# A change to a kernel

A Trainium2 kernel in Tile. Each change is traced through the code before it is run; then its result is given, and at the end why.

## The inputs

From the reference program:

~~~python
D_MODEL = 2048
BATCH = 1
SEQ = 256
DEPTH = 2
MEM_LEN = 256
HEAD_DIM = 128
MIX_W = D_MODEL
MEM_HEADS = 4
MEM_W = MEM_HEADS * HEAD_DIM
POOL_W = MIX_W - MEM_W
POOL_WINDOWS = (2, 4, 8, 16)
POOL_GROUPS = len(POOL_WINDOWS)
POOL_GC = POOL_W // POOL_GROUPS
NSA_W = MIX_W - MEM_W
NSA_HEADS = NSA_W // HEAD_DIM
NSA_KV_HEADS = 4
NSA_GROUP = NSA_HEADS // NSA_KV_HEADS
NSA_KV_W = NSA_KV_HEADS * HEAD_DIM
CMP_LEN = 32
CMP_STRIDE = 16
CMP_HID = 256
SEL_LEN = 64
SEL_TOPK = 16
WINDOW = 512
Q_CHUNK = 32
ROT_DIM = HEAD_DIM // 4
ROPE_THETA = 500000.0
NORM_EPS = 1e-6
FORCE_SCORE = 1e4
NEG_INF = -1e30
kernel_name = "yoco_pool_nsa_memory_hybrid"
_drawn_inputs = setup_inputs
def setup_inputs(seed: int = 0) -> dict:
    key = jax.random.key(seed)
    ks = jax.random.split(key, 20)
    n_a = DEPTH // 2
    n_b = DEPTH - n_a
    f32 = jnp.float32
    def w(k, shape, fan_in):
        return jax.random.normal(k, shape, f32) * (fan_in ** -0.5)
    def gain(k, shape):
        return 1.0 + 0.05 * jax.random.normal(k, shape, f32)
    x = jax.random.normal(ks[0], (BATCH, SEQ, D_MODEL), f32)
    mem = jax.random.normal(ks[1], (BATCH, MEM_LEN, D_MODEL), f32)
    offs = jax.random.randint(ks[2], (BATCH, 1), 0, 1024, dtype=jnp.int32)
    positions = (offs + jnp.arange(SEQ, dtype=jnp.int32)[None, :]).astype(jnp.int32)
    b_in_w = 2 * NSA_W + 3 * NSA_HEADS + 2 * MEM_W
    return {
        "x": x,
        "mem": mem,
        "positions": positions,
        "norm_g": gain(ks[3], (DEPTH, D_MODEL)),
        "mem_norm_g": gain(ks[4], (DEPTH, D_MODEL)),
        "w_mem_kv": w(ks[5], (DEPTH, D_MODEL, 2 * MEM_W), D_MODEL),
        "w_out": w(ks[6], (DEPTH, MIX_W, D_MODEL), MIX_W),
        "a_w_in": w(ks[7], (n_a, D_MODEL, 2 * POOL_W + 2 * MEM_W), D_MODEL),
        "a_w_pool": w(ks[8], (n_a, POOL_GROUPS, POOL_GC, POOL_GC), POOL_GC),
        "a_pool_scale": gain(ks[9], (n_a, POOL_W)),
        "b_w_in": w(ks[10], (n_b, D_MODEL, b_in_w), D_MODEL),
        "kv_norm_g": gain(ks[11], (D_MODEL,)),
        "w_kv": w(ks[12], (D_MODEL, 6 * NSA_KV_W), D_MODEL),
        "cmp_pe": 0.1 * jax.random.normal(ks[13], (2, CMP_LEN, HEAD_DIM), f32),
        "cmp_w1": w(ks[14], (2, CMP_LEN * HEAD_DIM, CMP_HID), CMP_LEN * HEAD_DIM),
        "cmp_w2": w(ks[15], (2, CMP_HID, HEAD_DIM), CMP_HID),
        "final_g": gain(ks[16], (D_MODEL,)),
    }
def setup_inputs(seed=0):
    import zlib
    import numpy as np
    out = dict(_drawn_inputs(seed))
    spreads = {}
    factors = {'mem_norm_g': 8.0, 'kv_norm_g': 8.0, 'cmp_pe': 4.576}
    for name, (base, spread) in spreads.items():
        noise = np.random.default_rng([zlib.crc32(name.encode()), seed]).standard_normal(out[name].shape)
        drawn = base * np.exp(spread * noise) if base else spread * noise
        out[name] = __import__('jax').numpy.asarray(drawn.astype(out[name].dtype))
    for name, factor in factors.items():
        out[name] = (out[name] * factor).astype(out[name].dtype)
    return out
~~~

## The kernel

This version passes the check below.

~~~python
import math
from collections import deque
import numpy as np
import concourse.bass as bass
import concourse.tile as tile
from concourse import mybir
from concourse._compat import with_exitstack
F32 = mybir.dt.float32
F32R = mybir.dt.float32r
BF16 = mybir.dt.bfloat16
I32 = mybir.dt.int32
AF = mybir.ActivationFunctionType
ALU = mybir.AluOpType
AX = mybir.AxisListType
PSUM = bass.MemoryType.PSUM
DRAM = bass.MemoryType.DRAM
P = 128
S = 256
D = 2048
KT = D // P
HD = 128
SCALE = HD ** -0.5
EPS = 1e-6
NEG = -2.0 ** 100
POOL_WINDOWS = (2, 4, 8, 16)
NCMP = 15
MAGIC = 12582912.0
C_BT = 0
BT_W = 144 + 128
C_M1 = C_BT + 4 * BT_W
C_MC = C_M1 + 256
C_RV = C_MC + 32
C_INV = C_RV + 2
C_N = C_INV + 16
def const_array():
    c = np.zeros((P, C_N), np.float32)
    t = np.arange(S)
    for gi, win in enumerate(POOL_WINDOWS):
        s_ = np.arange(S)[:, None]
        b = ((s_ <= t) & (s_ > t - win)) / np.minimum(t + 1, win) - (s_ == t)
        o = C_BT + gi * BT_W
        c[:, o:o + 144] = b[:128, :144]
        c[:, o + 144:o + BT_W] = b[128:, 128:]
    p = np.arange(P)[:, None]
    c[:, C_M1:C_M1 + 256] = np.where(np.arange(256)[None, :] <= p + 128, 0.0, NEG)
    n = np.arange(16)[None, :]
    for a in range(2):
        ok = (n < NCMP) & (16 * n + 31 <= p + 128 * a)
        c[:, C_MC + 16 * a:C_MC + 16 * a + 16] = np.where(ok, 0.0, NEG)
        c[:, C_RV + a] = (p[:, 0] + 128 * a) >= 31
    c[:, C_INV:C_INV + 16] = (500000.0 ** (-np.arange(16, dtype=np.float64) * 2.0 / 32)).astype(np.float32)[None, :]
    return c
def first_array(inputs):
    rows = [np.asarray(inputs[n]).reshape(-1, P) for n in ("mem_norm_g", "norm_g", "kv_norm_g", "a_pool_scale", "cmp_pe")]
    return np.ascontiguousarray(np.concatenate([np.eye(P, dtype=np.float32)] + [r.T for r in rows], axis=1))
@with_exitstack
def tile_trunk(ctx, tc, x, mem, xt, memt, positions, w_mem_kv, w_out, a_w_in, a_w_pool, b_w_in, w_kv, cmp_w1, cmp_w2,
               final_g, first, consts, out):
    nc = tc.nc
    V, A, G, T = nc.vector, nc.scalar, nc.gpsimd, nc.tensor
    def pool(name, bufs, **kw):
        return ctx.enter_context(tc.tile_pool(name=name, bufs=bufs, **kw))
    cp = pool("cp", 1)
    big = pool("big", 2)
    wr = pool("wr", 4)
    wsp = pool("wsp", 4)
    kvp = pool("kvp", 1)
    wk = pool("wk", 2)
    sm = pool("sm", 4)
    pj = pool("pj", 4, space=PSUM)
    ms = pool("ms", 3, space=PSUM)
    ot = pool("ot", 1, space=PSUM)
    dr = pool("dr", 1, space=DRAM)
    def f32(ap):
        return ap.bitcast(F32)
    bg = deque()
    def pump():
        while bg:
            try:
                return next(bg[0])
            except StopIteration:
                bg.popleft()
    def flush(upto=None):
        while bg and (upto is None or upto in bg):
            pump()
    def later(gen):
        bg.append(gen)
        return gen
    def natural():
        return wk.tile([P, 2, 512], F32, name="nat", tag="nat", bufs=3)
    def pst(name):
        return ms.tile([P, 512], F32, name=name, tag="ms")
    def qpair():
        return [wk.tile([P, S], F32R, name=f"q{i}", tag="q", bufs=6) for i in range(2)]
    def split_scaled(hi, lo, src, scale):
        A.activation(hi, src, AF.Copy, scale=scale)
        V.scalar_tensor_tensor(lo, src, scale, f32(hi), op0=ALU.mult, op1=ALU.subtract)
    def split(hi, lo, src):
        A.copy(hi, src)
        V.tensor_tensor(out=lo, in0=src, in1=f32(hi), op=ALU.subtract)
    def mm3(o, s, m, start, stop, **kw):
        T.matmul(o, s[0], m[1], start=start, stop=False, **kw)
        T.matmul(o, s[0], m[0], start=False, stop=False, **kw)
        T.matmul(o, s[1], m[0], start=False, stop=stop, **kw)
    def wload(src, gain=None, dst=None, parts=1):
        a, n = src.shape[1], src.shape[2]
        raw = wr.tile([P, 1024], F32, name="raw")[:, 0:a * n].rearrange("p (a n) -> p a n", n=n)
        for i in range(parts):
            i_ = slice(i * a // parts, (i + 1) * a // parts)
            nc.sync.dma_start(raw[:, i_, :], src[:, i_, :])
        wh, wl = dst or [wsp.tile([P, 1024], F32R, name=z)[:, 0:a * n].rearrange("p (a n) -> p a n", n=n)
                         for z in ("wh", "wl")]
        if gain is None:
            split(wh, wl, raw)
        else:
            for i in range(a):
                split_scaled(wh[:, i, :], wl[:, i, :], raw[:, i, :], gain[:, i:i + 1])
        return wh, wl
    def project(w, c0, nw, xs, gain=None, groups=None, pp=None, done=True, pre=None):
        wv = w.rearrange("(kt p) n -> p kt n", p=P)
        fresh = pp is None
        if fresh:
            pp = [pj.tile([P, 512], F32, name=f"pp{s}", tag="pp")[:, 0:nw] for s in range(2)]
        groups = list(range(KT // 2)) if groups is None else groups
        for i, kg in enumerate(groups):
            if pre:
                pre(kg)
            wt = wload(wv[:, 2 * kg:2 * kg + 2, c0:c0 + nw], gain[:, 2 * kg:2 * kg + 2] if gain is not None else None, parts=2 if pre and kg == 0 else 1)
            for a in range(2):
                k = 2 * kg + a
                first = fresh and i == 0 and a == 0
                last = done and i == len(groups) - 1 and a == 1
                for s in range(2):
                    r = slice(s * P, (s + 1) * P)
                    mm3(pp[s], [z[:, r] for z in xs[k]], [z[:, a, :] for z in wt], first, last)
            pump()
        return pp
    def rstd_of(ss, name):
        n = ss.shape[1]
        v = cp.tile([P, n], F32, name=name + "_v")
        V.reduce_sum(v, ss, axis=AX.X)
        V.tensor_scalar(v, v, 1.0 / D, EPS, op0=ALU.mult, op1=ALU.add)
        r = cp.tile([P, n], F32, name=name)
        G.tensor_tensor(out=r, in0=v, in1=mhalf.to_broadcast([P, n]), op=ALU.pow)
        return r
    def big_pair(name):
        h = big.tile([P, KT, S], F32R, name=name + "h", tag="bigh")
        l = big.tile([P, KT, S], F32R, name=name + "l", tag="bigl")
        return [(h[:, k, :], l[:, k, :]) for k in range(KT)]
    def square_sum(src, acc):
        jk = wk.tile([P, 512], BF16, name="sqj", tag="sqj", bufs=1)[:, 0:src.shape[1]]
        A.activation(jk, src, AF.Square, accum_out=acc)
    def two_T(nat, k0, dst, gain=None):
        ps = pst("psT").rearrange("p (a s) -> p a s", s=S)
        n = len(dst)
        for a in range(n):
            for t in range(2):
                T.transpose(ps[:, a, t * P:(t + 1) * P], nat[:, t, (k0 + a) * P:(k0 + a + 1) * P], ident)
        for a in range(n):
            if gain is None:
                split(*dst[a], ps[:, a, :])
            else:
                split_scaled(*dst[a], ps[:, a, :], gain[:, a:a + 1])
    def rows_scaled(pp, r, nw):
        nat = natural()
        for t in range(2):
            A.activation(nat[:, t, 0:nw], pp[t][:, 0:nw], AF.Copy, scale=r[:, t:t + 1])
        return nat
    def silu_gate(pp, r, nw):
        gn = natural()
        for t in range(2):
            A.activation(gn[:, t, 0:nw], pp[t], AF.Silu, scale=r[:, t:t + 1])
        return gn
    def values(pp, r, vv):
        for t in range(2):
            split_scaled(vv[0][:, t, :], vv[1][:, t, :], pp[t], r[:, t:t + 1])
    def keys_T(nat, hi, lo):
        for h0 in (0, 2):
            ps = pst("psH").rearrange("p (a s) -> p a s", s=S)
            for a in range(2):
                for t in range(2):
                    T.transpose(ps[:, a, t * P:(t + 1) * P], nat[:, t, (h0 + a) * P:(h0 + a + 1) * P], ident)
            split(hi[:, h0:h0 + 2], lo[:, h0:h0 + 2], ps.rearrange("p a (t m) -> p a t m", m=P))
            yield
    def q_T(nat, h):
        ps = pst("psQ")[:, 0:S]
        for t in range(2):
            T.transpose(ps[:, t * P:(t + 1) * P], nat[:, t, h * P:(h + 1) * P], ident)
        q = qpair()
        split(q[0], q[1], ps)
        return q
    def gate_T(gn, h):
        ps = pst("psG")[:, 0:S]
        for t in range(2):
            T.transpose(ps[:, t * P:(t + 1) * P], gn[:, t, h * P:(h + 1) * P], ident)
        gt = wk.tile([P, S], F32, name="gt", tag="gt", bufs=4)
        A.copy(gt, ps)
        return gt
    def gated_out(o, gt, yh, yl):
        y = wk.tile([P, S], F32, name="yf", tag="yf", bufs=2)
        V.tensor_tensor(out=y, in0=o, in1=gt, op=ALU.mult)
        A.copy(yh, y)
        G.tensor_tensor(out=yl, in0=y, in1=f32(yh), op=ALU.subtract)
    def mem_attention(qn, gn, kT, vv, ys):
        qs, gt, pms = {}, {}, {}
        def scores(h):
            sc = pst("scm").rearrange("p (t m) -> p t m", m=S)
            for t in range(2):
                r = slice(t * P, (t + 1) * P)
                mm3(sc[:, t, :], [z[:, r] for z in qs[h]], [z[:, h, :] for z in kT], True, True)
            mx = sm.tile([P, 2], F32, name="mmx")
            V.reduce_max(mx, sc, axis=AX.X)
            V.tensor_scalar(mx, mx, -SCALE, None, op0=ALU.mult)
            pm = wk.tile([P, 800], F32, name="pm", tag="pm", bufs=2)[:, 0:512].rearrange("p (t m) -> p t m", m=S)
            su = sm.tile([P, 2], F32, name="msu")
            for t in range(2):
                A.activation(pm[:, t, :], sc[:, t, :], AF.Exp, bias=mx[:, t:t + 1], scale=SCALE,
                             accum_out=su[:, t:t + 1])
            V.reciprocal(su, su)
            for t in range(2):
                V.tensor_scalar(pm[:, t, :], pm[:, t, :], su[:, t:t + 1], None, op0=ALU.mult)
            pms[h] = pm
        def transposed(h):
            ps = pst("ptm").rearrange("p (a s) -> p a s", s=S)
            for m in range(2):
                for t in range(2):
                    T.transpose(ps[:, m, t * P:(t + 1) * P], pms[h][:, t, m * P:(m + 1) * P], ident)
            pt = [wk.tile([P, 2, S], F32R, name=f"pA{i}", tag=f"pA{i}") for i in range(2)]
            split(*pt, ps)
            pms[h] = pt
        def outs(h):
            o = ot.tile([P, 512], F32, name="o_m", tag="ot")[:, 0:S]
            for m in range(2):
                mm3(o, [z[:, m, h * HD:(h + 1) * HD] for z in vv], [z[:, m, :] for z in pms[h]], m == 0, m == 1)
            gated_out(o, gt[h], *ys[h])
        qs[0] = q_T(qn, 0)
        yield
        for i in range(5):
            if i < 4:
                scores(i)
                yield
            if i + 1 < 4:
                qs[i + 1] = q_T(qn, i + 1)
            if i < 4:
                gt[i] = gate_T(gn, i)
                yield
            if i:
                transposed(i - 1)
                yield
                outs(i - 1)
                yield
    fst = cp.tile([P, 128 + 156], F32, name="fst")
    nc.scalar.dma_start(fst, first)
    ident, cols = fst[:, 0:128], fst[:, 128:]
    memg = [cols[:, 0:16], cols[:, 16:32]]
    ng = [cols[:, 32:48], cols[:, 48:64]]
    kvg = cols[:, 64:80]
    psc = cols[:, 80:92]
    pecol = [cols[:, 92:124], cols[:, 124:156]]
    cst = cp.tile([P, C_N], F32, name="cst")
    mask1 = cst[:, C_M1:C_M1 + 256]
    mask0 = cst[:, C_M1 + 128:C_M1 + 256]
    invf = cst[:, C_INV:C_INV + 16]
    mhalf = cp.tile([P, 1], F32, name="mhalf")
    G.memset(mhalf, -0.5)
    posi = cp.tile([P, 3], I32, name="posi")
    G.memset(posi, 0)
    wz = wk.tile([P, 512], BF16, name="wz", tag="sqj", bufs=1)
    V.memset(wz, 0.0)
    wo = ot.tile([P, 512], F32, name="wo", tag="ot")
    for i in range(11):
        T.matmul(wo, wz[:, 0:128], wz, start=i == 0, stop=i == 10)
    trig = cp.tile([P, 3, 2, 32], F32, name="trig")
    def rotary_tables():
        nc.sync.dma_start(cst, consts)
        nc.sync.dma_start(posi[:, 0:2], positions.rearrange("o (t p) -> p (o t)", p=P))
        for g in range(4):
            nc.sync.dma_start(posi[16 * g:16 * g + NCMP, 2:3],
                              positions[0, 31:31 + 16 * NCMP - 15:16].rearrange("(n o) -> n o", o=1))
        yield
        yield
        posf = cp.tile([P, 3], F32, name="posf")
        V.tensor_copy(posf, posi)
        ang = wk.tile([P, 48], F32, name="ang", tag="rp1", bufs=1)
        kk = wk.tile([P, 48], F32, name="kk", tag="rp2", bufs=1)
        for a in range(3):
            V.tensor_scalar(ang[:, 16 * a:16 * a + 16], invf, posf[:, a:a + 1], None, op0=ALU.mult)
        V.tensor_scalar(kk, ang, 1.0 / (2 * math.pi), MAGIC, op0=ALU.mult, op1=ALU.add)
        V.tensor_scalar(kk, kk, -MAGIC, None, op0=ALU.add)
        yield
        rem = 2 * math.pi
        for bits in (5, 14, 22, None):
            piece = rem if bits is None else math.floor(rem * 2 ** bits) / 2 ** bits
            rem -= piece
            V.scalar_tensor_tensor(ang, kk, -piece, ang, op0=ALU.mult, op1=ALU.add)
        V.tensor_scalar(ang, ang, 3.1415925, -3.1415925, op0=ALU.min, op1=ALU.max)
        yield
        angv = ang.rearrange("p (a j) -> p a j", j=16)
        sn = cp.tile([P, 3, 16], F32, name="sn")
        A.activation(sn, angv, AF.Sin)
        hs = cp.tile([P, 3, 16], F32, name="hs")
        A.activation(hs, angv, AF.Sin, scale=0.5)
        V.tensor_tensor(out=hs, in0=hs, in1=hs, op=ALU.mult)
        V.tensor_scalar(trig[:, :, 0, 0:16], hs, -2.0, 1.0, op0=ALU.mult, op1=ALU.add)
        V.tensor_scalar(trig[:, :, 0, 16:32], hs, -2.0, 1.0, op0=ALU.mult, op1=ALU.add)
        V.tensor_scalar(trig[:, :, 1, 0:16], sn, -1.0, None, op0=ALU.mult)
        V.tensor_copy(trig[:, :, 1, 16:32], sn)
        yield
    def rope(v, h, a0, na, np_=P):
        cb = trig[:np_, a0:a0 + na, 0, :].unsqueeze(2).to_broadcast([np_, na, h, 32])
        sl = trig[:np_, a0:a0 + na, 1, 0:16].unsqueeze(2).to_broadcast([np_, na, h, 16])
        sh = trig[:np_, a0:a0 + na, 1, 16:32].unsqueeze(2).to_broadcast([np_, na, h, 16])
        t1 = wk.tile([P, 2, 4, 32], F32, name="rp1", tag="rp1", bufs=1)[:np_, 0:na, 0:h, :]
        t2 = wk.tile([P, 2, 4, 32], F32, name="rp2", tag="rp2", bufs=1)[:np_, 0:na, 0:h, :]
        V.tensor_tensor(out=t1, in0=v[:, :, :, 0:32], in1=cb, op=ALU.mult)
        V.tensor_tensor(out=t2[:, :, :, 0:16], in0=v[:, :, :, 16:32], in1=sl, op=ALU.mult)
        V.tensor_tensor(out=t2[:, :, :, 16:32], in0=v[:, :, :, 0:16], in1=sh, op=ALU.mult)
        V.tensor_tensor(out=v[:, :, :, 0:32], in0=t1, in1=t2, op=ALU.add)
    def heads(nat, n):
        return nat[:, :, 0:n * HD].rearrange("p t (h d) -> p t h d", d=HD)
    memT = big_pair("mt")
    mv = mem[0].rearrange("(t p) d -> p t d", p=P)
    mss = cp.tile([P, 2, 4], F32, name="mss")
    def split_T(src, c, n, dst, gain=None):
        rt = natural().rearrange("p t n -> p (t n)")[:, 0:n * S].rearrange("p (k s) -> p k s", s=S)
        nc.sync.dma_start(rt, src[:, c:c + n, :])
        for i in range(n):
            if gain is None:
                split(*dst[c + i], rt[:, i, :])
            else:
                split_scaled(*dst[c + i], rt[:, i, :], gain[:, c + i:c + i + 1])
    def pre_mem(kg):
        split_T(memt, 2 * kg, 2, memT)
    def squares(src, acc):
        for c in range(4):
            xn = natural()
            nc.sync.dma_start(xn, src[:, :, c * 512:(c + 1) * 512])
            yield
            for t in range(2):
                square_sum(xn[:, t, :], acc[:, t, c:c + 1])
            yield
    kT0 = kvp.tile([P, 2, 4, S], F32R, name="ak", tag="ak")
    v0 = kvp.tile([P, 2, 2, 512], F32R, name="av", tag="av")
    kT0, v0 = [kT0[:, i] for i in range(2)], [v0[:, i] for i in range(2)]
    pp = project(w_mem_kv[0], 0, 512, memT, memg[0], pre=pre_mem)
    sq = later(squares(mv, mss))
    p1 = project(w_mem_kv[0], 512, 512, memT, memg[0])
    flush(sq)
    rm = rstd_of(mss, "rm")
    later(keys_T(rows_scaled(pp, rm, 512), *[z.rearrange("p h (t m) -> p h t m", m=P) for z in kT0]))
    x0 = big_pair("x0")
    xv = x[0].rearrange("(t p) d -> p t d", p=P)
    xss = cp.tile([P, 2, 4], F32, name="xss")
    def x_parts():
        for c in range(0, KT, 4):
            split_T(xt, c, 4, x0, ng[0])
            yield
    values(p1, rm, v0)
    later(rotary_tables())
    later(x_parts())
    later(squares(xv, xss))
    kT1 = kvp.tile([P, 2, 4, S], F32R, name="bk", tag="bk")
    v1 = kvp.tile([P, 2, 2, 512], F32R, name="bv", tag="bv")
    kT1, v1 = [kT1[:, i] for i in range(2)], [v1[:, i] for i in range(2)]
    pp = project(w_mem_kv[1], 0, 512, memT, memg[1])
    later(keys_T(rows_scaled(pp, rm, 512), *[z.rearrange("p h (t m) -> p h t m", m=P) for z in kT1]))
    pp = project(w_mem_kv[1], 512, 512, memT, memg[1])
    values(pp, rm, v1)
    flush()
    rx = rstd_of(xss, "rx")
    y0 = big_pair("y0")
    qn = rows_scaled(project(a_w_in[0], 3072, 512, x0), rx, 512)
    gn = silu_gate(project(a_w_in[0], 3584, 512, x0), rx, 512)
    later(mem_attention(qn, gn, kT0, v0, y0[12:]))
    def pooled(g, un, ds_, wps):
        bt = cst[:, C_BT + g * BT_W:C_BT + (g + 1) * BT_W]
        wpv = a_w_pool[0, g].rearrange("(a p) n -> p a n", p=P)
        for c in range(3):
            pool_, tags = (kvp, ("vc0", "vc1")) if c == 2 else (wk, ("pB0", "pB1"))
            dst = [pool_.tile([P, 512], F32R, name=f"wp{i}", tag=tags[i])[:, 0:384]
                   .rearrange("p (a n) -> p a n", n=384) for i in range(2)]
            wps.append(wload(wpv[:, c:c + 1, :], dst=dst))
            ps = pst("pool")[:, 0:S]
            c_ = slice(c * P, (c + 1) * P)
            T.matmul(ps[:, 0:144], un[:, 0, c_], bt[:, 0:144], start=True, stop=False, skip_group_check=True)
            T.matmul(ps[:, 128:256], un[:, 1, c_], bt[:, 144:272], start=False, stop=True, skip_group_check=True)
            d = qpair()
            split(d[0], d[1], ps)
            ds_.append(d)
            yield
    def mixed(g, sg, ds_, wps):
        for t in range(2):
            ps = pst("mix")[:, 0:384]
            r = slice(t * P, (t + 1) * P)
            for c in range(3):
                mm3(ps, [z[:, r] for z in ds_[c]], [z[:, 0, :] for z in wps[c]], c == 0, c == 2)
            V.tensor_tensor(out=sg[:, t, 0:384], in0=ps, in1=sg[:, t, 0:384], op=ALU.mult)
            yield
        for c0, n in ((0, 2), (2, 1)):
            k = 3 * g + c0
            two_T(sg, c0, y0[k:k + n], psc[:, k:k + n])
            yield
    for g in range(4):
        un = rows_scaled(project(a_w_in[0], 384 * g, 384, x0), rx, 384)
        if g == 0:
            flush()
        ds_, wps = [], []
        pl = later(pooled(g, un, ds_, wps))
        sg = silu_gate(project(a_w_in[0], 1536 + 384 * g, 384, x0), rx, 384)
        flush(pl)
        mx_ = later(mixed(g, sg, ds_, wps))
    h1d = dr.tile([S, D], F32, name="h1d")
    h1v = h1d.rearrange("(t p) d -> p t d", p=P)
    ov = out[0].rearrange("(t p) d -> p t d", p=P)
    h1 = big_pair("h1")
    ss1 = cp.tile([P, 2, 4], F32, name="ss1")
    def h1_T(xr, c):
        yield
        for j in range(2):
            k = 4 * c + 2 * j
            two_T(xr, 2 * j, h1[k:k + 2])
            yield
    for c in range(4):
        n_ = slice(c * 512, (c + 1) * 512)
        if c == 0:
            pp = project(w_out[0], 0, 512, y0, groups=[6, 7, 0, 1, 2, 3], done=False)
            flush()
            pp = project(w_out[0], 0, 512, y0, groups=[4, 5], pp=pp)
        else:
            pp = project(w_out[0], c * 512, 512, y0)
        xr = natural()
        nc.sync.dma_start(xr, xv[:, :, n_])
        for t in range(2):
            V.tensor_tensor(out=xr[:, t, :], in0=pp[t], in1=xr[:, t, :], op=ALU.add)
            square_sum(xr[:, t, :], ss1[:, t, c:c + 1])
        nc.gpsimd.dma_start(h1v[:, :, n_], xr)
        later(h1_T(xr, c))
    bw = b_w_in[0]
    pp = project(bw, 3108, 512, h1, ng[1], groups=[0, 1, 2, 3, 4, 5], done=False)
    flush()
    pp = project(bw, 3108, 512, h1, ng[1], groups=[6, 7], pp=pp)
    r1 = rstd_of(ss1, "r1")
    nr1 = cp.tile([P, 2], F32, name="nr1")
    V.tensor_scalar(nr1, r1, -1.0, None, op0=ALU.mult)
    y1 = big_pair("y1")
    qn = rows_scaled(pp, r1, 512)
    gn = silu_gate(project(bw, 3620, 512, h1, ng[1]), r1, 512)
    later(mem_attention(qn, gn, kT1, v1, y1[12:]))
    kcn = kvp.tile([64, 128], F32, name="kcn")
    vs = kvp.tile([P, 2, 2, 512], F32R, name="vs", tag="ak")
    vw = kvp.tile([P, 2, 2, 512], F32R, name="vw", tag="av")
    vs, vw = [vs[:, i] for i in range(2)], [vw[:, i] for i in range(2)]
    vc = [kvp.tile([P, 4, HD], F32R, name=f"vc{i}", tag=f"vc{i}") for i in range(2)]
    def compress(idx, nat):
        zs = [kvp.tile([P, 32, 4, 16], F32R, name=f"z{i}", tag=("bk", "bv")[i]) for i in range(2)]
        pe = pecol[idx]
        for g in range(4):
            z = wk.tile([P, 800], F32, name="z", tag="pm", bufs=2)[:, 0:512].rearrange("p (l n) -> p l n", n=16)
            ps = pst("psC")[:, 0:S]
            for t in range(2):
                T.transpose(ps[:, t * P:(t + 1) * P], nat[:, t, g * P:(g + 1) * P], ident)
            G.memset(z[:, 16:32, 15:16], 0.0)
            pv = ps.rearrange("p (n l) -> p l n", l=16)
            V.tensor_tensor(out=z[:, 0:16, :], in0=pv, in1=pe[:, 0:16].unsqueeze(2).to_broadcast([P, 16, 16]), op=ALU.add)
            V.tensor_tensor(out=z[:, 16:32, 0:15], in0=pv[:, :, 1:16],
                            in1=pe[:, 16:32].unsqueeze(2).to_broadcast([P, 16, 15]), op=ALU.add)
            split(zs[0][:, :, g, :], zs[1][:, :, g, :], z)
            yield
        yield
        w1 = cmp_w1[idx].rearrange("(l p) n -> p l n", p=P)
        hp = ot.tile([P, 512], F32, name="hp", tag="ot")[0:64, 0:256]
        for lg in range(8):
            wt = wload(w1[:, 4 * lg:4 * lg + 4, :])
            for a in range(4):
                l = 4 * lg + a
                mm3(hp, [z[:, l, :, :] for z in zs], [z[:, a, :] for z in wt], l == 0, l == 31)
            yield
        hn = wk.tile([64, 256], F32, name="hn", tag="pm", bufs=2)
        A.activation(hn, hp, AF.Silu)
        yield
        ps = pst("hT")[:, 0:128].rearrange("p (a n) -> p a n", n=64)
        for a in range(2):
            T.transpose(ps[:, a, :], hn[:, a * P:(a + 1) * P], ident[:64, :64])
        hh = [z[:, 0:128].rearrange("p (a n) -> p a n", n=64) for z in qpair()]
        split(*hh, ps)
        w2 = wload(cmp_w2[idx].rearrange("(a p) n -> p a n", p=P))
        yield
        if idx == 0:
            o = ot.tile([P, 512], F32, name="kco", tag="ot")[0:64, 0:128]
            for a in range(2):
                mm3(o, [z[:, a, :] for z in hh], [z[:, a, :] for z in w2], a == 0, a == 1)
            V.tensor_copy(kcn, o)
            rope(kcn.unsqueeze(1).unsqueeze(1), 1, 2, 1, 64)
        else:
            o = ot.tile([P, 512], F32, name="vco", tag="ot")[0:16, :].rearrange("p (g d) -> p g d", d=HD)
            for g in range(4):
                n_ = slice(16 * g, 16 * g + 16)
                for a in range(2):
                    mm3(o[:, g, :], [z[:, a, n_] for z in hh], [z[:, a, :] for z in w2], a == 0, a == 1)
            split(vc[0][0:16], vc[1][0:16], o)
        yield
    kcr = rows_scaled(project(w_kv, 0, 512, h1, kvg), r1, 512)
    pp = project(w_kv, 512, 512, h1, kvg)
    flush()
    later(compress(0, kcr))
    vcn = rows_scaled(pp, r1, 512)
    values(project(w_kv, 1536, 512, h1, kvg), r1, vs)
    later(compress(1, vcn))
    values(project(w_kv, 2560, 512, h1, kvg), r1, vw)
    ksn = rows_scaled(project(w_kv, 1024, 512, h1, kvg), r1, 512)
    rope(heads(ksn, 4), 4, 0, 2)
    flush()
    kn = [kvp.tile([P, 4, 528], F32R, name=f"kn{i}", tag=("bk", "bv")[i]) for i in range(2)]
    def cmp_keys():
        ps = pst("kcT")[:, 0:64]
        T.transpose(ps, kcn, ident[:64, :64])
        split(*[z[:, :, 0:16] for z in kn], ps.rearrange("p (g n) -> p g n", n=16))
        yield
    def keys_of(off):
        return [z[:, :, 16:528].rearrange("p g (t b m) -> p g t b m", b=2, m=128)[:, :, :, off, :] for z in kn]
    later(cmp_keys())
    later(keys_T(ksn, *keys_of(0)))
    kwn = rows_scaled(project(w_kv, 2048, 512, h1, kvg), r1, 512)
    rope(heads(kwn, 4), 4, 0, 2)
    later(keys_T(kwn, *keys_of(1)))
    gates = cp.tile([P, 2, 36], F32, name="gates")
    def nsa_heads():
        qs, gt, pms = {}, {}, {}
        def scores(g, h):
            q0, q1 = [z[:, 0:P] for z in qs[g, h]], [z[:, P:S] for z in qs[g, h]]
            pm = wk.tile([P, 800], F32, name="pm", tag="pm", bufs=2)
            s0, s1 = pst("sc0"), pst("sc1")
            mm3(s0[:, 0:272], q0, [z[:, g, 0:272] for z in kn], True, True)
            mm3(s0[:, 272:400], q1, [z[:, g, 400:528] for z in kn], True, True)
            mm3(s1[:, 0:400], q1, [z[:, g, 0:400] for z in kn], True, True)
            mx = sm.tile([P, 2, 3], F32, name="nmx")
            su = sm.tile([P, 2, 3], F32, name="nsu")
            half = sm.tile([P, 1], F32, name="half")
            low = -3.0e38
            def masked(o, n, src, mk, start, acc):
                dst = pm[:, o:o + n]
                if len(src.shape) == 3:
                    dst, mk = [z.rearrange("p (a m) -> p a m", m=128) for z in (dst, mk)]
                V.tensor_tensor_reduce(dst, src, mk, 1.0, start, ALU.add, ALU.max, acc)
            masked(0, 16, s0[:, 0:16], cst[:, C_MC:C_MC + 16], low, mx[:, 0, 0:1])
            masked(16, 128, s0[:, 16:144], mask0, low, mx[:, 0, 1:2])
            masked(144, 128, s0[:, 144:272], mask0, low, mx[:, 0, 2:3])
            masked(672, 128, s0[:, 272:400], mask0, low, half)
            masked(272, 16, s1[:, 0:16], cst[:, C_MC + 16:C_MC + 32], low, mx[:, 1, 0:1])
            masked(288, 256, s1[:, 16:400].rearrange("p (a m) -> p a m", m=128)[:, ::2, :], mask1, low, mx[:, 1, 1:2])
            masked(544, 128, s1[:, 144:272], mask1[:, 0:128], half, mx[:, 1, 2:3])
            segs = [(0, 16, 0, 0), (16, 128, 0, 1), (144, 128, 0, 2), (272, 16, 1, 0), (288, 256, 1, 1), (544, 256, 1, 2)]
            V.tensor_scalar(mx, mx, -SCALE, None, op0=ALU.mult)
            for o, n, t, b in segs:
                A.activation(pm[:, o:o + n], pm[:, o:o + n], AF.Exp, bias=mx[:, t, b:b + 1], scale=SCALE,
                             accum_out=su[:, t, b:b + 1])
            cf = sm.tile([P, 2, 3], F32, name="ncf")
            V.reciprocal(cf, su)
            hd = 3 * g + h
            V.tensor_tensor(out=cf, in0=cf, in1=gates[:, :, 3 * hd:3 * hd + 3], op=ALU.mult)
            for o, n, t, b in segs:
                V.tensor_scalar(pm[:, o:o + n], pm[:, o:o + n], cf[:, t, b:b + 1], None, op0=ALU.mult)
            pms[g, h] = pm
        def transposed(g, h):
            pm = pms[g, h]
            pa = pst("ptA").rearrange("p (a s) -> p a s", s=S)
            for a in range(2):
                T.transpose(pa[:, a, 0:P], pm[:, 16 + 128 * a:144 + 128 * a], ident)
                T.transpose(pa[:, a, P:S], pm[:, 288 + 256 * a:416 + 256 * a], ident)
            pA = [wk.tile([P, 2, S], F32R, name=f"pA{i}", tag=f"pA{i}") for i in range(2)]
            split(*pA, pa)
            pb = pst("ptB")
            for a in range(2):
                T.transpose(pb[:, a * P:(a + 1) * P], pm[:, 416 + 256 * a:544 + 256 * a], ident)
                T.transpose(pb[0:16, 256 + a * P:256 + (a + 1) * P], pm[:, 272 * a:272 * a + 16], ident)
            pB = [wk.tile([P, 512], F32R, name=f"pB{i}", tag=f"pB{i}") for i in range(2)]
            split(*[z[0:16, 256:512] for z in pB], pb[0:16, 256:512])
            split(*[z[:, 0:256] for z in pB], pb[:, 0:256])
            pms[g, h] = pA, pB
        def outs(g, h):
            pA, pB = pms.pop((g, h))
            hd = 3 * g + h
            o = ot.tile([P, 512], F32, name="o_n", tag="ot")[:, 0:S]
            d_ = slice(g * HD, (g + 1) * HD)
            kw = dict(skip_group_check=True)
            mm3(o, [z[:, 0, d_] for z in vs], [z[:, 0, :] for z in pA], True, False, **kw)
            mm3(o, [z[:, 0, d_] for z in vw], [z[:, 1, :] for z in pA], False, False, **kw)
            mm3(o[:, P:S], [z[:, 1, d_] for z in vs], [z[:, 0:128] for z in pB], False, False, **kw)
            mm3(o[:, P:S], [z[:, 1, d_] for z in vw], [z[:, 128:256] for z in pB], False, False, **kw)
            mm3(o, [z[0:16, g, :] for z in vc], [z[0:16, 256:512] for z in pB], False, True, **kw)
            gated_out(o, gt.pop((g, h)), *y1[hd])
        todo = [(g, h) for g in (3, 0, 1, 2) for h in range(3)]
        def ready(i, what):
            while i < len(todo) and todo[i][0] not in what:
                yield
        yield from ready(0, qns)
        qs[todo[0]] = q_T(qns[todo[0][0]], todo[0][1])
        yield
        for i in range(len(todo) + 1):
            last = i >= len(todo) - 3
            if i < len(todo):
                scores(*todo[i])
                yield
            if i + 1 < len(todo):
                yield from ready(i + 1, qns)
                qs[todo[i + 1]] = q_T(qns[todo[i + 1][0]], todo[i + 1][1])
            yield
            if i:
                j = i - 1
                transposed(*todo[j])
                if not last:
                    yield
                yield from ready(j, gns)
                gt[todo[j]] = gate_T(gns[todo[j][0]], todo[j][1])
                yield
                outs(*todo[j])
                done.append(todo[j])
                yield
    qns, gns, done = {}, {}, []
    def project_q(g):
        pq = project(bw, 384 * g, 420 if g == 3 else 384, h1, ng[1])
        if g == 3:
            for t in range(2):
                A.activation(gates[:, t, :], pq[t][:, 384:420], AF.Exp, scale=nr1[:, t:t + 1])
            V.tensor_scalar(gates, gates, 1.0, None, op0=ALU.add)
            V.reciprocal(gates, gates)
            for t in range(2):
                gc = gates[:, t, :].rearrange("p (h b) -> p h b", b=3)[:, :, 0]
                V.tensor_scalar(gc, gc, cst[:, C_RV + t:C_RV + t + 1], None, op0=ALU.mult)
        qn = rows_scaled(pq, r1, 384)
        rope(heads(qn, 3), 3, 0, 2)
        qns[g] = qn
    def project_gate(g):
        gns[g] = silu_gate(project(bw, 1572 + 384 * g, 384, h1, ng[1]), r1, 384)
    for g in (3, 0, 1, 2):
        project_q(g)
        if g == 3:
            later(nsa_heads())
        project_gate(g)
    fgv = final_g.rearrange("(o n) -> o n", o=1)
    ss2 = cp.tile([P, 2, 5], F32, name="ss2")
    hg = [kvp.tile([P, D], F32, name=f"hg{t}", tag=("ak", "av")[t]) for t in range(2)]
    early, mid = [6, 7, 5, 0], [1, 2]
    def heads_done(n):
        while len(done) < n:
            pump()
    def residual(n_):
        xr = natural()
        nc.sync.dma_start(xr[:, :, 0:n_.stop - n_.start], h1v[:, :, n_])
        fgb = wk.tile([P, 512], F32, name="fgb", tag="pm", bufs=2)[:, 0:n_.stop - n_.start]
        nc.sync.dma_start(fgb, fgv[:, n_].to_broadcast([P, n_.stop - n_.start]))
        return xr, fgb
    def finish(pp_, xr, fgb, n_, t, part):
        w_ = n_.stop - n_.start
        V.tensor_tensor(out=xr[:, t, 0:w_], in0=pp_, in1=xr[:, t, 0:w_], op=ALU.add)
        square_sum(xr[:, t, 0:w_], ss2[:, t, part:part + 1])
        V.tensor_tensor(out=hg[t][:, n_], in0=xr[:, t, 0:w_], in1=fgb, op=ALU.mult)
    def store(t):
        r2 = cp.tile([P, 1], F32, name=f"r2_{t}")
        V.tensor_scalar(r2, ss2[:, t, 4:5], 1.0 / D, part[:, t:t + 1], op0=ALU.mult, op1=ALU.add)
        G.tensor_tensor(out=r2, in0=r2, in1=mhalf, op=ALU.pow)
        for i, (o, n) in enumerate(((0, 384), (1408, 256), (384, 512), (1664, 384), (896, 512))):
            z = hg[t][:, o:o + n]
            if i % 2:
                A.activation(z, z, AF.Copy, scale=r2)
            else:
                V.tensor_scalar(z, z, r2, None, op0=ALU.mult)
            (nc.scalar if i % 2 else nc.sync).dma_start(ov[:, t, o:o + n], z)
    cn = [slice(512 * c, 512 * c + 512) for c in range(3)] + [slice(1536, 1792), slice(1792, 2048)]
    heads_done(6)
    p0 = project(w_out[1], 0, 512, y1, groups=early, done=False)
    p1 = project(w_out[1], 512, 512, y1, groups=early, done=False)
    heads_done(9)
    p0 = project(w_out[1], 0, 512, y1, groups=mid, pp=p0, done=False)
    p1 = project(w_out[1], 512, 512, y1, groups=mid, pp=p1, done=False)
    heads_done(11)
    p0 = project(w_out[1], 0, 512, y1, groups=[3], pp=p0, done=False)
    p1 = project(w_out[1], 512, 512, y1, groups=[3], pp=p1, done=False)
    flush()
    p0 = project(w_out[1], 0, 512, y1, groups=[4], pp=p0)
    z0 = residual(cn[0])
    for t in range(2):
        finish(p0[t], *z0, cn[0], t, 0)
    p1 = project(w_out[1], 512, 512, y1, groups=[4], pp=p1)
    z1 = residual(cn[1])
    for t in range(2):
        finish(p1[t], *z1, cn[1], t, 1)
    lw = [big.tile([P, KT, 256], F32R, name=f"lw{i}", tag=("bigh", "bigl")[i]) for i in range(2)]
    wv = w_out[1].rearrange("(kt p) n -> p kt n", p=P)
    def last_weights():
        for kq in range(4):
            k_ = slice(4 * kq, 4 * kq + 4)
            wload(wv[:, k_, cn[4]], dst=[z[:, k_, :] for z in lw])
            yield
            yield
    later(last_weights())
    p2 = project(w_out[1], 1024, 512, y1)
    z2 = residual(cn[2])
    for t in range(2):
        finish(p2[t], *z2, cn[2], t, 2)
    p3 = project(w_out[1], 1536, 256, y1)
    z3, z4 = residual(cn[3]), None
    flush()
    for t in range(2):
        finish(p3[t], *z3, cn[3], t, 3)
    z4 = residual(cn[4])
    part = cp.tile([P, 2], F32, name="part")
    V.reduce_sum(part, ss2[:, :, 0:4], axis=AX.X)
    V.tensor_scalar(part, part, 1.0 / D, EPS, op0=ALU.mult, op1=ALU.add)
    for t in range(2):
        p4 = pj.tile([P, 512], F32, name="p4", tag="pp")[:, 0:256]
        r = slice(t * P, (t + 1) * P)
        for k in range(KT):
            mm3(p4, [z[:, r] for z in y1[k]], [z[:, k, :] for z in lw], k == 0, k == KT - 1)
        finish(p4, *z4, cn[4], t, 4)
        store(t)
_INS = ['x', 'mem', 'positions', 'w_mem_kv', 'w_out', 'a_w_in', 'a_w_pool', 'b_w_in', 'w_kv', 'cmp_w1', 'cmp_w2',
        'final_g']
_OUTS = [((1, 256, 2048), 'float32')]
def kernel(**inputs):
    import concourse.bacc as _bacc
    from concourse.bass_utils import run_bass_kernel_spmd as _run
    nc = _bacc.Bacc("TRN2", target_bir_lowering=False, num_devices=1)
    arrays, args = {}, []
    arrs = [(n, np.ascontiguousarray(inputs[n])) for n in _INS]
    for n in ("x", "mem"):
        arrs.append((n + "t", np.ascontiguousarray(inputs[n][0].T.reshape(KT, P, S).transpose(1, 0, 2))))
    arrs = arrs[:2] + arrs[-2:] + arrs[2:-2]
    arrs += [("first", first_array(inputs)), ("consts", const_array())]
    for name, a in arrs:
        arrays[f"in_{name}_dram"] = a
        args.append(nc.dram_tensor(f"in_{name}_dram", a.shape, mybir.dt.from_np(a.dtype), kind="ExternalInput").ap())
    for i, (shape, dtype) in enumerate(_OUTS):
        dt = mybir.dt.from_np(np.dtype(dtype))
        args.append(nc.dram_tensor(f"out_{i}_dram", shape, dt, kind="ExternalOutput").ap())
    with tile.TileContext(nc, schedule_with_timeline_sim=True) as tc:
        tile_trunk(tc, *args)
    r = _run(nc, [arrays], core_ids=[0])
    got = tuple(r.results[0][f"out_{i}_dram"] for i in range(len(_OUTS)))
    return got[0]
~~~

## The check

Each version is built for the chip and then run in the instruction-level simulator with its race detector on. The run must end, and the outputs must be finite and agree with the reference within bounds. A version can fail by a data race, a semaphore race, a deadlock, NaN or inf, wrong values, a read of memory that it has not written, or a refusal by the build. The simulator fills memory that was never written with NaN and refuses most reads of bytes that still belong to an earlier tile. Tile gives a tile its slot at its first write; tiles of one tag take their slots in the order in which the code first writes them, while other ready work may be reordered; a deadlock over slots is found when the kernel is built.

## Change 1, to the kernel above

~~~diff
--- before.py
+++ after.py
@@ -146,6 +146,8 @@
     def big_pair(name):
         h = big.tile([P, KT, S], F32R, name=name + "h", tag="bigh")
         l = big.tile([P, KT, S], F32R, name=name + "l", tag="bigl")
+        return by_rows(h, l)
+    def by_rows(h, l):
         return [(h[:, k, :], l[:, k, :]) for k in range(KT)]
     def square_sum(src, acc):
         jk = wk.tile([P, 512], BF16, name="sqj", tag="sqj", bufs=1)[:, 0:src.shape[1]]
@@ -197,7 +199,7 @@
         A.copy(gt, ps)
         return gt
     def gated_out(o, gt, yh, yl):
-        y = wk.tile([P, S], F32, name="yf", tag="yf", bufs=2)
+        y = wk.tile([P, S], F32, name="yf", tag="yf", bufs=2)[:, 0:o.shape[1]]
         V.tensor_tensor(out=y, in0=o, in1=gt, op=ALU.mult)
         A.copy(yh, y)
         G.tensor_tensor(out=yl, in0=y, in1=f32(yh), op=ALU.subtract)
@@ -442,7 +444,8 @@
     r1 = rstd_of(ss1, "r1")
     nr1 = cp.tile([P, 2], F32, name="nr1")
     V.tensor_scalar(nr1, r1, -1.0, None, op0=ALU.mult)
-    y1 = big_pair("y1")
+    y1hl = [big.tile([P, KT, S], F32R, name=f"y1{z}", tag="big" + z) for z in "hl"]
+    y1 = by_rows(*y1hl)
     qn = rows_scaled(pp, r1, 512)
     gn = silu_gate(project(bw, 3620, 512, h1, ng[1]), r1, 512)
     later(mem_attention(qn, gn, kT1, v1, y1[12:]))
@@ -525,7 +528,7 @@
     later(keys_T(kwn, *keys_of(1)))
     gates = cp.tile([P, 2, 36], F32, name="gates")
     def nsa_heads():
-        qs, gt, pms = {}, {}, {}
+        qs, gt, pms, late = {}, {}, {}, {}
         def scores(g, h):
             q0, q1 = [z[:, 0:P] for z in qs[g, h]], [z[:, P:S] for z in qs[g, h]]
             pm = wk.tile([P, 800], F32, name="pm", tag="pm", bufs=2)
@@ -575,7 +578,12 @@
                 T.transpose(pb[0:16, 256 + a * P:256 + (a + 1) * P], pm[:, 272 * a:272 * a + 16], ident)
             pB = [wk.tile([P, 512], F32R, name=f"pB{i}", tag=f"pB{i}") for i in range(2)]
             split(*[z[0:16, 256:512] for z in pB], pb[0:16, 256:512])
-            split(*[z[:, 0:256] for z in pB], pb[:, 0:256])
+            if g in batched:
+                if h == 0:
+                    late[g] = kvp.tile([P, 2048], F32R, name=f"late{g}", tag=batched[g])
+                split(*[second(g, z)[:, :, h, :] for z in range(2)], pb[:, 0:256].rearrange("p (a s) -> p a s", s=P))
+            else:
+                split(*[z[:, 0:256] for z in pB], pb[:, 0:256])
             pms[g, h] = pA, pB
         def outs(g, h):
             pA, pB = pms.pop((g, h))
@@ -585,10 +593,35 @@
             kw = dict(skip_group_check=True)
             mm3(o, [z[:, 0, d_] for z in vs], [z[:, 0, :] for z in pA], True, False, **kw)
             mm3(o, [z[:, 0, d_] for z in vw], [z[:, 1, :] for z in pA], False, False, **kw)
-            mm3(o[:, P:S], [z[:, 1, d_] for z in vs], [z[:, 0:128] for z in pB], False, False, **kw)
-            mm3(o[:, P:S], [z[:, 1, d_] for z in vw], [z[:, 128:256] for z in pB], False, False, **kw)
+            if g not in batched:
+                mm3(o[:, P:S], [z[:, 1, d_] for z in vs], [z[:, 0:128] for z in pB], False, False, **kw)
+                mm3(o[:, P:S], [z[:, 1, d_] for z in vw], [z[:, 128:256] for z in pB], False, False, **kw)
             mm3(o, [z[0:16, g, :] for z in vc], [z[0:16, 256:512] for z in pB], False, True, **kw)
-            gated_out(o, gt.pop((g, h)), *y1[hd])
+            if g not in batched:
+                gated_out(o, gt.pop((g, h)), *y1[hd])
+                done.append(hd)
+                return
+            gated_out(o[:, 0:P], gt[g, h][:, 0:P], *[z[:, 0:P] for z in y1[hd]])
+            A.copy(first_part(g)[:, h, :], o[:, P:S])
+        def outs_late(g):
+            d_ = slice(g * HD, (g + 1) * HD)
+            o = ot.tile([P, 512], F32, name="o_l", tag="ot")[:, 0:384]
+            pb = [second(g, z).rearrange("p a h s -> p a (h s)") for z in range(2)]
+            mm3(o, [z[:, 1, d_] for z in vs], [z[:, 0, :] for z in pb], True, False)
+            mm3(o, [z[:, 1, d_] for z in vw], [z[:, 1, :] for z in pb], False, True)
+            y = first_part(g)
+            V.tensor_tensor(out=y, in0=y, in1=o.rearrange("p (h s) -> p h s", s=P), op=ALU.add)
+            for h in range(3):
+                V.tensor_tensor(out=y[:, h, :], in0=y[:, h, :], in1=gt.pop((g, h))[:, P:S], op=ALU.mult)
+            yh, yl = [z[:, 3 * g:3 * g + 3, P:S] for z in y1hl]
+            A.copy(yh, y)
+            G.tensor_tensor(out=yl, in0=y, in1=f32(yh), op=ALU.subtract)
+            done.extend(range(3 * g, 3 * g + 3))
+        batched = {3: "ak", 0: "av", 1: "ak"}
+        def second(g, z):
+            return late[g][:, 768 * z:768 * z + 768].rearrange("p (a h s) -> p a h s", a=2, s=P)
+        def first_part(g):
+            return f32(late[g][:, 1536:1920]).rearrange("p (h s) -> p h s", s=P)
         todo = [(g, h) for g in (3, 0, 1, 2) for h in range(3)]
         def ready(i, what):
             while i < len(todo) and todo[i][0] not in what:
@@ -614,7 +647,9 @@
                 gt[todo[j]] = gate_T(gns[todo[j][0]], todo[j][1])
                 yield
                 outs(*todo[j])
-                done.append(todo[j])
+                if todo[j][0] in batched and todo[j][1] == 2:
+                    yield
+                    outs_late(todo[j][0])
                 yield
     qns, gns, done = {}, {}, []
     def project_q(g):
~~~

### Trace

1. The hunks, in the diff's order.
 - `by_rows` is split out of `big_pair`. It lists the same 16 row views and touches no memory.
 - `gated_out` slices its scratch tile `y` (wk tag "yf", 2 slots) to `o.shape[1]` columns.
 - `y1` is now built from `y1hl`, two `big` tiles of tags "bigh" and "bigl".
 - `nsa_heads` gains the dict `late`.
 - `transposed` writes the second-key-half probabilities of batched groups into `late[g]`, a `kvp` tile of 2048 F32R with tag `batched[g]`, in place of `pB[:, 0:256]`.
 - `outs` skips two `mm3` calls for batched groups, gates only columns 0:128 and copies columns 128:256 to `first_part(g)`.
 - `outs_late(g)`, `batched`, `second` and `first_part` are new. `outs_late` uses PSUM tag "ot", `late[g]`, `gt` and `y1hl`.
 - `done` is now extended inside `outs` and `outs_late`, and the main loop calls `outs_late` after h == 2.

2. `by_rows` and `y1hl`. The names expand to "y1h" and "y1l", and the tags to "bigh" and "bigl", with shape [128, 16, 256]. These are what `big_pair("y1")` made. The first writes still come from `gated_out` in `mem_attention`, rows 12 to 15. Nothing moves here.

3. `gated_out` at two widths. Callers in `mem_attention` and unbatched groups pass `o` of 256 columns, so the slice is the whole tile. The batched call passes `o[:, 0:P]`, `gt[g, h][:, 0:P]` and `z[:, 0:P]`, all 128 wide. The shapes agree. GpSimd reads `y` and `yh`, both in SBUF, so no PSUM operand reaches it.

4. The index arithmetic in `late[g]`. `second(g, 0)` covers 0:768, `second(g, 1)` covers 768:1536 and `first_part` covers 1536:1920. Each 768 is a=2 by h=3 by s=128. The largest index, 1919, is below 2048. `second(g, z)[:, :, h, :]` is [128, 2, 128], matching `pb[:, 0:256].rearrange("p (a s) -> p a s", s=P)`. For h = 0, 1, 2 every column that `outs_late` reads is written. This holds as indexing.

5. The PSUM group in `outs` with two matmul sets gone. The first `mm3` has start True over all 256 columns; the vs, vw and vc parts accumulate, and the last has stop True. For query half 1, the key-half-1 terms are missing from columns 128:256, and `outs_late` adds them. Its `o` is 384 fp32 columns, 1536 bytes, inside one 2 KiB bank as the Trainium skill's PSUM page requires of a matmul output. Tag "ot" has one slot: `o_l` follows the `A.copy` and the gated multiply that read `o_n`, neither of which needs `o_l`. The sum is algebraically right, since the coefficients are already in `pm`.

6. Do the held `gt` tiles exhaust 4 slots? For g = 3, `gt` of (3,0), (3,1) and (3,2) are held until `outs_late(3)`, which pops all three. `gate_T` of (0,0) is issued afterwards, in trip i = 4. At most 3 are held. Closed by `gt.pop((g, h))` in the loop of `outs_late`.

7. The `done` count. Group 3 adds 3, group 0 makes 6, group 1 makes 9, then group 2 adds one per head. `heads_done(6)` therefore sees heads 9, 10, 11, 0, 1, 2. `early` is [6, 7, 5, 0], rows 12 to 15, 10, 11, 0 and 1, all written by then. `mid` [1, 2] is rows 2 to 5, covered at 9 (heads 3, 4, 5). Group 3 needs rows 6 and 7, covered at 11. `done` and `batched` are bound before their first use: `batched` in the body of `nsa_heads` ahead of its main loop, and `done` since the generator is pumped only after `qns, gns, done` is assigned.

8. The slots of `late[g]`. The table is `batched = {3: "ak", 0: "av", 1: "ak"}`, and `kvp = pool("kvp", 1)`, so each tag has exactly one slot. Who holds them at that point? Layer 0's `kT0` and `v0` held "ak" and "av" and have no accessor after layer 0's memory attention. Next come `vs = kvp.tile([P, 2, 2, 512], F32R, name="vs", tag="ak")` and `vw = kvp.tile(..., tag="av")`, written by `values(project(w_kv, 1536, ...), r1, vs)` and the 2560 call, long before `nsa_heads` starts. Each is 2 x 2 x 512 x 4 = 8192 bytes, and `late[g]` is 2048 x 4 = 8192 bytes; the sole slot holds one of these tiles at a time.

9. Are `vs` and `vw` dead by the first write of `late`? First trip: todo[0] is (3, 0). In trip i = 1, `transposed(3, 0)` makes `late[3]` with tag "ak" and writes it by `split(*[second(g, z)[:, :, h, :] ...])`. Later in the same trip, `outs(3, 0)` runs `mm3(o, [z[:, 0, d_] for z in vs], ...)`. All twelve heads read `vs` and `vw`, up to (2, 2). So `vs` is live at the first write of `late[3]`.

10. Could the write of `late[3]` merely be delayed until the later reads of `vs` have finished? A slot passes on when the old tile is released, and the release depends on all its accessors. One accessor of `vs` is in `outs_late(3)`: `mm3(o, [z[:, 1, d_] for z in vs], [z[:, 0, :] for z in pb], True, False)`. Its moving operand `pb` is `second(3, z)`, which is `late[3]`. So that matmul waits for the splits into `late[3]`; the splits wait for slot "ak"; the slot waits for the release of `vs`; and the release waits for that matmul. This is a closed cycle.

11. Does any reordering open it? Moving other ready work does not remove either edge: the matmul takes `vs` and `late[3]` as its two operands at once, so the two tiles must coexist in a slot that holds one. Group 0 has the same cycle on "av": `late[0]` needs the slot of `vw`, and `mm3(o, [z[:, 1, d_] for z in vw], ...)` in `outs_late(0)` reads both. `late[1]` after `late[3]` on "ak" would by itself be an ordinary succession, since `outs_late(3)` ends first.

12. Could it show as a stale read instead? For that, `late[3]` would have to receive the slot while `vs` still has pending readers, which the release rule of step 10 excludes. `hg` uses "ak" and "av" too, but its first writes are in `finish`, after `flush()`, when all heads are done; that use is sound and shows where these slots actually become free.

13. Weighing. The indexing, PSUM group, gate slots and head counts close in steps 3 to 7. The fault found is the tag choice: `late[3]` asks for the only "ak" slot while `vs` is needed together with it. It is met on every schedule, and first at group 3. The forecast is that slot allocation finds no way forward while the kernel is built: a deadlock.

Verdict before the run: it deadlocks (chance of passing: 3 in 100).

### Result

The version deadlocked.

~~~text
DeadlockException: Deadlock detected!
Tile late3_6099 (needed by I-6100, InstTensorCopy from kernel.py::99) is waiting for a slot of tag 'ak' of pool 'kvp' (bufs=1); all of that tag's slots are held by vs_4009.
Tile o_n_6488 (needed by I-6489, InstMatmult from kernel.py::102) is waiting for a slot of tag 'ot' of pool 'ot' (bufs=1); all of that tag's slots are held by o_n_6192.
Tile psG_6648 (needed by I-6649, InstMatmult from kernel.py::197) is waiting for a slot of tag 'ms' of pool 'ms' (bufs=3); all of that tag's slots are held by ptB_6090, ptB_6432, ptB_6617.
Tile nat_6970 (needed by I-6971, InstActivation from kernel.py::169) is waiting for a slot of tag 'nat' (without tag= or offset=, a tile's tag is its name) of pool 'wk' (bufs=3); all of that tag's slots are held by nat_6142, nat_6365, nat_6653.
Tile pp0_7261 (needed by I-7271, InstMatmult from kernel.py::102) is waiting for a slot of tag 'pp' of pool 'pj' (bufs=4); all of that tag's slots are held by pp0_6656, pp0_6979, pp1_6657, pp1_6980.
Tile wh_7418 (needed by I-7420, InstActivation from kernel.py::96) is waiting for a slot of tag 'wh' (without tag= or offset=, a tile's tag is its name) of pool 'wsp' (bufs=4); all of that tag's slots are held by wh_7265, wh_7300, wh_7333, wh_7391.
Tile raw_7586 (needed by I-7587, InstDMACopy from kernel.py::110) is waiting for a slot of tag 'raw' (without tag= or offset=, a tile's tag is its name) of pool 'wr' (bufs=4); all of that tag's slots are held by raw_7416, raw_7457, raw_7482, raw_7517.
If the tiles on a line above must be live at the same time, raise bufs= for their tag or give some of them another tag.
  line 771, in kernel: with tile.TileContext(nc, schedule_with_timeline_sim=True) as tc:
~~~

## Trying a fix

Steps 9 and 10 found it: `late3` waits on tag 'ak' (bufs=1), held by `vs`, although `outs_late` needs both; 'av' repeats this with `vw`. A repair must supply other storage. Rows of `y1hl` awaiting a later group and the spent half of `gt` need no new slots.

~~~diff
--- before.py
+++ after.py
@@ -529,5 +529,5 @@
     gates = cp.tile([P, 2, 36], F32, name="gates")
     def nsa_heads():
-        qs, gt, pms, late = {}, {}, {}, {}
+        qs, gt, pms = {}, {}, {}
         def scores(g, h):
             q0, q1 = [z[:, 0:P] for z in qs[g, h]], [z[:, P:S] for z in qs[g, h]]
@@ -580,6 +580,4 @@
             split(*[z[0:16, 256:512] for z in pB], pb[0:16, 256:512])
             if g in batched:
-                if h == 0:
-                    late[g] = kvp.tile([P, 2048], F32R, name=f"late{g}", tag=batched[g])
                 split(*[second(g, z)[:, :, h, :] for z in range(2)], pb[:, 0:256].rearrange("p (a s) -> p a s", s=P))
             else:
@@ -603,5 +601,5 @@
                 return
             gated_out(o[:, 0:P], gt[g, h][:, 0:P], *[z[:, 0:P] for z in y1[hd]])
-            A.copy(first_part(g)[:, h, :], o[:, P:S])
+            A.copy(gt[g, h][:, 0:P], o[:, P:S])
         def outs_late(g):
             d_ = slice(g * HD, (g + 1) * HD)
@@ -610,17 +608,13 @@
             mm3(o, [z[:, 1, d_] for z in vs], [z[:, 0, :] for z in pb], True, False)
             mm3(o, [z[:, 1, d_] for z in vw], [z[:, 1, :] for z in pb], False, True)
-            y = first_part(g)
-            V.tensor_tensor(out=y, in0=y, in1=o.rearrange("p (h s) -> p h s", s=P), op=ALU.add)
             for h in range(3):
-                V.tensor_tensor(out=y[:, h, :], in0=y[:, h, :], in1=gt.pop((g, h))[:, P:S], op=ALU.mult)
-            yh, yl = [z[:, 3 * g:3 * g + 3, P:S] for z in y1hl]
-            A.copy(yh, y)
-            G.tensor_tensor(out=yl, in0=y, in1=f32(yh), op=ALU.subtract)
+                gh = gt.pop((g, h))
+                V.tensor_tensor(out=gh[:, 0:P], in0=gh[:, 0:P], in1=o[:, h * P:(h + 1) * P], op=ALU.add)
+                gated_out(gh[:, 0:P], gh[:, P:S], *[z[:, P:S] for z in y1[3 * g + h]])
             done.extend(range(3 * g, 3 * g + 3))
-        batched = {3: "ak", 0: "av", 1: "ak"}
+        batched = {3: 0, 0: 3, 1: 6}
         def second(g, z):
-            return late[g][:, 768 * z:768 * z + 768].rearrange("p (a h s) -> p a h s", a=2, s=P)
-        def first_part(g):
-            return f32(late[g][:, 1536:1920]).rearrange("p (h s) -> p h s", s=P)
+            rows = y1hl[z][:, batched[g]:batched[g] + 3, :].rearrange("p k s -> p (k s)")
+            return rows.rearrange("p (a h s) -> p a h s", a=2, s=P)
         todo = [(g, h) for g in (3, 0, 1, 2) for h in range(3)]
         def ready(i, what):
~~~

No slot is requested for the batched data, so the cycle is gone without more SBUF. Three rows of 256 hold exactly 2 x 3 x 128 values; groups 3, 0 and 1 borrow rows 0, 3 and 6 onward, and `outs_late` reads them before the next group overwrites them. `gt` stays at three held tiles of four. The risk is a rearranged view being refused or overlapping accesses inside `y1hl` being ordered badly; both look small. Chance of passing: 88 in 100.

The patched version passed the check.

The run confirms that the kernel builds and passes with `late[g]` gone; it was not run on a chip. This cures the fault: `vs` and `vw` stay live beside data held in `y1hl` and `gt`. The wider second-half matmuls remain, but the add, rounding and subtraction over three heads at once become per-head steps. Group 0 must also finish reading borrowed rows 3 to 5 before group 1 writes them. A separate tag for `late[g]`, given SBUF room, would be another place for the second-key-half probabilities, with the partial sums left in `gt` as in the patch.

## Why change 1 failed

A new tile waits until the holder of its slot is released, and the release waits for all of the holder's accessors. The message names the holder, `vs`, and the tile that waits, `late3`; the code shows that an accessor of `vs` in `outs_late(3)` also reads `late[3]`. Before the change these lines were protected because nothing was first written under "ak" or "av" while the heads ran: `hg` came only after `flush()`. A second loop is likely, through tag "ot": `A.copy(first_part(g)[:, h, :], o[:, P:S])` reads the held `o_n` tile and writes the unplaced one, so the next head's matmuls on `vs` cannot start. The remaining lines of the message are likely queues behind these.

On a chip. The build stops while the instructions are being ordered, so no program exists and nothing reaches a chip.

The trace in hindsight. Recounted: `vs` takes 2 x 2 x 512 x 4 = 8192 bytes and `late[g]` 2048 x 4 = 8192; the last index used is 1919; at most 3 `gt` tiles are held of 4.

Steps 9 and 10 decided it, and they hold. The trace did not follow the likely shorter loop on tag "ot". The parallel cycle on "av" in step 11 follows from the code, but no run tested it alone, since the failing build already stopped with `late[3]` unplaced. In the patched version the numbers in `batched` are row offsets and no tag is shared, so it lacks that cycle too.

To carry over. When a change places a new tile in an existing tag of a one-slot pool, list every accessor of the tile that holds the slot, and look for one that also uses the new tile, or that waits for it through other instructions or other slots. Either closes a deadlock. With more slots under the tag, the same test applies to each holder once all of them are held, and it closes a deadlock if every one of them has such an accessor.
